# A change to a kernel

A Trainium2 kernel in raw Bass. Each change is traced through the code before it is run; then its result is given, and at the end why.

## The inputs

From the reference program:

~~~python
D_MODEL = 1024
BATCH = 1
SEQ = 256
DEPTH = 2
N_MIXERS = 2
PLE_DIM = 256
FFN_HIDDEN = ((8 * D_MODEL // 3 + 255) // 256) * 256
DA_HEADS = 8
DA_HEAD_DIM = D_MODEL // (2 * DA_HEADS)
Q_BLOCK = 128
NA_HEADS = 16
NA_HEAD_DIM = D_MODEL // NA_HEADS
GRID_W = 64
NA_KR = 8
NA_KC = 16
NORM_EPS = 1e-6
SUBLN_EPS = 1e-5
N_HEADS = 16
HEAD_DIM = D_MODEL // N_HEADS
HD = N_HEADS * HEAD_DIM
D_FF = ((8 * D_MODEL + 3 * 256 - 1) // (3 * 256)) * 256
BLOCK_Q = 128
N_A = DEPTH // 2
N_B = DEPTH - N_A
EPS = 1e-6
_drawn_inputs = setup_inputs
def setup_inputs(seed=0):
    out = dict(first_inputs(seed))
    for name, value in second_inputs(seed + 1).items():
        if name != "x":
            out[name + "_2"] = value
    return out
def setup_inputs(seed=0):
    import zlib
    import numpy as np
    out = dict(_drawn_inputs(seed))
    spreads = {}
    factors = {'norm_ple': 5.791,
     'da_lambda_k1': 8.0,
     'da_lambda_q2': 8.0,
     'na_b_qkv': 3.836,
     'attn_norm_g_2': 2.789,
     'shared_norm_g_2': 3.397,
     'shared_b_f_2': 5.372,
     'shared_k_norm_g_2': 8.0,
     'fox_q_norm_g_2': 8.0,
     'ple_norm_g_2': 8.0}
    for name, (base, spread) in spreads.items():
        noise = np.random.default_rng([zlib.crc32(name.encode()), seed]).standard_normal(out[name].shape)
        drawn = base * np.exp(spread * noise) if base else spread * noise
        out[name] = __import__('jax').numpy.asarray(drawn.astype(out[name].dtype))
    for name, factor in factors.items():
        out[name] = (out[name] * factor).astype(out[name].dtype)
    return out
~~~

## The kernel

This version passes the check below. Parts that the changes do not touch are left out, as marked.

~~~python
from contextlib import ExitStack
import math
import concourse.bass as bass
from concourse import mybir
F32 = mybir.dt.float32
F32R = mybir.dt.float32r
BF16 = mybir.dt.bfloat16
ALU = mybir.AluOpType
ACT = mybir.ActivationFunctionType
AX_X = mybir.AxisListType.X
P = 128
S = 256
T = S // P
D = 1024
KB = D // P
# ... lines 16 to 19 left out
HG = 4
L_DA, L_NA, L_SB, L_FX = range(4)
LAYERS = 4
SCALE = 0.125
LAM_INIT = 0.8 - 0.6 * math.exp(-0.3 * 0)
# ... lines 25 to 27 left out
RING = 6
AHEAD = RING - 2
# ... lines 30 to 32 left out
U_WO = U_QKV + HG * GROUP_UNITS
# ... lines 34 to 65 left out
def steps(tables, L, s):
    found = []
    for j in range(HG):
# ... lines 69 to 72 left out
def around_split(tables, L, s):
    before, after = [], []
    for j in range(HG):
# ... lines 76 to 80 left out
def keys(L, t):
    return P if L >= L_SB and t == 0 else S
def p_blocks(L, t):
    n = keys(L, t) // P
    if L == L_DA:
        return [(0, b, k) for b in range(2) for k in range(n)]
    return [(q, b, k) for q in range(2) for b in range(2) for k in range(n)]
def turn_events():
# ... lines 89 to 96 stand in the diff
                ev.append(("flogT", L))
            if L == L_FX and s == 4:
                ev.append(("fcum", L))
            for name, j in steps(PE_STEPS, L, s):
                if name == "turnqk":
                    ev += [("qk", L, j, t) for t in range(T)]
                elif name.startswith("turnp"):
                    t = int(name[-1])
                    ev += [("p", L, j, t, n) for n in range(len(p_blocks(L, t)) // 4)]
                elif name.startswith("pv"):
                    ev.append(("pv", L, j, int(name[-1])))
                elif name == "turno":
                    ev.append(("o", L, j))
            if s == U_GU0:
                ev += [("x", L, 1, q) for q in range(4)]
            if s == U_GU0 + 2:
                ev.append(("side", L))
            if U_FFN <= s < U_PROJ_A and (s - U_FFN) % 6 == 1:
                ev += [("g", L, (s - U_FFN) // 6, t) for t in range(T)]
            if s == U_PROJ_A:
                ev += [("g", L, NG - 1, t) for t in range(T)]
            if s == U_GATE:
                ev += [("x", L, 2, q) for q in range(4)]
    return ev
EV_LIST = turn_events()
EV = {x: n for n, x in enumerate(EV_LIST)}
# ... lines 123 to 128 left out
GAIN_SHARED, GAIN_SUB, GAIN_K, GAIN_Q, GAIN_ROWS = 96, 104, 105, 106, 107
def halves(q):
    return q // 2, q % 2
def unit_parts(L, s):
    if s < U_WO:
        b = s % GROUP_UNITS
        kv_gain = GAIN_SHARED if L == L_FX else GAIN_MIX[L]
        if b >= QK_UNITS:
            return [(256 * k, 256 * k + 256, kv_gain + 4 * (b - QK_UNITS) + k) for k in range(4)]
        if L == L_FX:
            return [(512 * k + 256 * x, 512 * k + 256 * x + 256, g + 2 * b + k)
                    for k in range(2) for x, g in enumerate((GAIN_MIX[L], GAIN_SHARED))]
        return [(512 * k, 512 * k + 512, GAIN_MIX[L] + 2 * b + k) for k in range(2)]
    if s < U_GU0:
        return [(0, 1024, GAIN_SUB if L == L_DA else None)]
    if s < U_PROJ_A:
        b = s - U_GU0 if s < U_FFN else (s - U_FFN) % 6
        if b < 4:
            return [(0, 512, GAIN_FFN[L] + 2 * b), (512, 1024, GAIN_FFN[L] + 2 * b + 1)]
        return [(0, 1024, None)]
    if s < U_GATE:
        return [(0, 1024, None)]
    return [(0, 1024, GAIN_PLE[L] + s - U_GATE)]
def build(nc, a, out):
    ctx = ExitStack()
    with ctx:
        def sb(name, shape, dt=F32):
            return ctx.enter_context(nc.sbuf_tensor(name, shape, dt))
        def ps(name, shape):
            return ctx.enter_context(nc.psum_tensor(name, shape, F32))
        def sem(name):
            return ctx.enter_context(nc.semaphore(name))
        raw = sb("raw", [P, RING, 1024])
        whi = sb("whi", [P, RING, 1024], F32R)
        wlo = sb("wlo", [P, RING, 1024], F32R)
        h = sb("h", [P, T, D])
        xhi = sb("xhi", [P, KB, S], F32R)
        xlo = sb("xlo", [P, KB, S], F32R)
        ohi = sb("ohi", [P, KB, S], F32R)
        olo = sb("olo", [P, KB, S], F32R)
        ghi = sb("ghi", [P, 2, S], F32R)
        glo = sb("glo", [P, 2, S], F32R)
        phi = sb("phi", [P, 2, S], F32R)
        plo = sb("plo", [P, 2, S], F32R)
        side = sb("side", [P, T, PD])
        qkv = sb("qkv", [P, 2, T, 768])
        qkT = sb("qkT", [P, 4, S])
        z = sb("z", [P, T, 1024])
        aT = sb("aT", [P, T, 1024])
        bias = sb("bias", [P, T, HG, 1024])
        o = sb("o", [P, T, 256])
        nab = sb("nab", [P, 2, 768])
        fin_gain = sb("fin_gain", [P, D])
        ident = sb("ident", [P, P])
        gain_rows = sb("gain_rows", [P, P])
        gain = sb("gain", [P, GAIN_ROWS])
# ... lines 185 to 191 stand in the diff
        lamc = sb("lamc", [P, T, 2])
        ss_o = sb("ss_o", [P, T, 2])
        r_o = sb("r_o", [P, T, 2])
        ss_h = sb("ss_h", [P, T, 8])
        r_h = sb("r_h", [P, T, 8])
        lam_in = sb("lam_in", [P, 4, 64])
        lam = sb("lam", [P, 4])
        strict = sb("strict", [P, S])
        incl = sb("incl", [P, P])
# ... lines 201 to 208 stand in the diff
        fT, nfcT = o[0:16, 0, :], o[0:16, 1, :]
        ones_sb, zeros_sb = sb("ones_sb", [P, 1]), sb("zeros_sb", [P, 1])
        dist = nab[:, :, 0:S]
        nfc = sb("nfc", [P, T, 16])
        rpb_rows = nab[0:120, 0, S:S + 62].rearrange("p (i c) -> p i c", i=2)
        rpb_back = nab[0:120, 1, S:S + 62].rearrange("p (i c) -> p i c", i=2)
        rpb_dram = nc.dram_tensor("rpb_scratch", (120, 2, 31), F32, kind="Internal").ap()
        nfc_dram = nc.dram_tensor("nfc_scratch", (16, S), F32, kind="Internal").ap()
        acc = [ps(f"acc{b}", [P, 512]) for b in range(4)]
        sc = ps("sc", [P, 2, 512])
        tb = [ps(f"turn{b}", [P, 512]) for b in range(2)]
        weights_in = [sem(f"weights_in{i}") for i in range(RING)]
        hi_done, lo_done, unit_done = sem("hi_done"), sem("lo_done"), sem("unit_done")
        acc_done = sem("acc_done")
        bank_out = [sem(f"bank_out{b}") for b in range(4)]
        gu_done, gu_out = sem("gu_done"), sem("gu_out")
        sig_done, gmid = sem("sig_done"), sem("gmid")
        gated = sem("gated")
        proj_out, gate_sig = sem("proj_out"), sem("gate_sig")
# ... lines 228 to 237 stand in the diff
                                                   sem("e_ready"))
        a_ready, sp_ready, arg_ready = sem("a_ready"), sem("sp_ready"), sem("arg_ready")
        so_ready, ro_ready = sem("so_ready"), sem("ro_ready")
        rpb_load, rpb_store = sem("rpb_load"), sem("rpb_store")
        bias_ready, rpb_in = sem("bias_ready"), sem("rpb_in")
# ... lines 243 to 249 stand in the diff
        out_ready, out_stored = sem("out_ready"), sem("out_stored")
        def acc_wait(eng, L, g, b, last):
            if g < HG:
                done, own = 2 * g + b // 2 + 1, b % 2 == 0
            else:
                done, own = 2 * HG + 3 * (g - HG) + b + 1, b < 3
            if own:
                eng.wait_ge(acc_done, (2 * HG + 3 * (GROUPS - HG)) * L + done)
            else:
                eng.wait_ge(unit_done, UNITS * L + last + 1)
        def wait_out(eng, e):
            eng.wait_ge(turn_out[e % 2], e // 2 + 1)
# ... lines 262 to 264 left out
        qkv_cols = [[(w, x * D) for x in range(3)] for w in (a["da_w_qkv"][0], a["na_w_qkv"][0], a["sb_w_qkv_2"][0])]
        qkv_cols.append([(a["fox_w_q_2"][0], 0), (a["shared_w_kvf_2"], 0), (a["shared_w_kvf_2"], D)])
# ... lines 267 to 277 left out
        def _(sp):
            def load(u, parts, turns=0):
                if not isinstance(turns, int) or u >= RING:
                    sp.wait_ge(lo_done, turns * 6 + (u - RING + 1))
                for dst, src, n in parts:
# ... lines 283 to 288 stand in the diff
                parts = []
                for sx, (w, off) in enumerate(((gate, 0), (up, at))):
                    src = w[2 * b * P:(2 * b + 2) * P, bass.ds(c0 + off, GC_COLS)]
                    parts.append((dst[:, sx], src.rearrange("(k p) c -> p k c", p=P), 1))
                return parts
            for L in range(LAYERS):
                base = UNITS * L
# ... lines 296 to 301 stand in the diff
                                  .rearrange("(k p) c -> p k c", p=P), 1) for x, (w, at) in enumerate((q_w, k_w))])
                    else:
                        w, at = v_w
                        v_rows = w[4 * (b - QK_UNITS) * P:4 * (b - QK_UNITS + 1) * P, at + j * 256:at + j * 256 + 256]
                        load(u, [(raw[:, u % RING, :].rearrange("p (k c) -> p k c", k=4),
                                  v_rows.rearrange("(k p) c -> p k c", p=P), 2)])
                for kb in range(KB):
                    u = base + U_WO + kb
                    load(u, [(raw[:, u % RING, :], rows(wo_w[L], kb, 0, D), 2)])
# ... lines 311 to 313 left out
                with sp.Fori(0, NG - 1) as i:
# ... lines 315 to 317 left out
                    for b in range(2):
                        u = base + U_FFN + 4 + b
                        src = down_w[L].rearrange("(g k p) c -> g k p c", k=2, p=P)[bass.ds(i, 1), b]
                        load(u, [(raw[:, u % RING, :], src.rearrange("g p c -> p (g c)"), 2)], i)
                def proj_parts(u, half):
                    dst = raw[:, u % RING, :].rearrange("p (k c) -> p k c", k=2)
                    return [(dst, proj_w[L][:, half * 512:half * 512 + 512].rearrange("(k p) c -> p k c", p=P), 2)]
# ... lines 325 to 334 left out
            for q in range(4):
                hf, t = halves(q)
                sp.wait_ge(bank_out[q], GROUPS * LAYERS)
                sp.dma_start(out[0, t * P:(t + 1) * P, hf * 512:hf * 512 + 512],
                             h[:, t, hf * 512:hf * 512 + 512]).then_inc(out_stored, 16)
            sp.wait_ge(out_stored, 64)
        @block.gpsimd
        def _(pool):
            links = [0]
            def link(ins):
                links[0] += 1
                ins.then_inc(pool_link, 1)
                pool.wait_ge(pool_link, links[0])
# ... lines 348 to 369 left out
            link(pool.memset(incl[:, :], 0.0))
            link(pool.affine_select(out=incl[:, :], in_=incl[:, :], compare_op=ALU.is_ge, fill=MASKED,
# ... lines 372 to 375 left out
            link(pool.tensor_scalar(rpb_back[:, :, :], rpb_rows[:, :, ::-1], 1.0, 1.0 / SCALE, ALU.mult, ALU.mult))
            pool.dma_start(rpb_dram[:, :, :], rpb_back[:, :, :]).then_inc(rpb_store, 16)
            link(pool.memset(window[:, :], 0.0))
            for r in range(2):
                w = window[64 * r:64 * r + 64]
                link(pool.affine_select(out=w[:, 0:48], in_=w[:, 0:48], compare_op=ALU.is_ge, fill=MASKED,
                                        base=8, pattern=[[1, 48]], channel_multiplier=-1))
                link(pool.affine_select(out=w[:, 16:64], in_=w[:, 16:64], compare_op=ALU.is_gt, fill=MASKED,
                                        base=8 - 16, pattern=[[-1, 48]], channel_multiplier=1))
            def rms(dst, src, n, width, eps, ready):
                link(pool.tensor_scalar(dst, src, 1.0 / width, eps, ALU.mult, ALU.add))
                pool.tensor_tensor(dst, dst, powm[:, 0:n], ALU.pow).then_inc(ready, 1)
            def norm(L, n):
                i = NORM[(L, n)] - 1
                pool.wait_ge(ss_ready, 2 * (i + 1))
                rms(rstd[:, i, :], ss[:, i, :], 2, D, EPS, rstd_ready)
            def load_side(L):
# ... lines 393 to 399 stand in the diff
                pool.tensor_tensor(dst[:, :, 0:P], src[:, :, 0:P], m, ALU.add)
                pool.tensor_tensor(src[:, :, P:S], src[:, :, P:S], m, ALU.add).then_inc(bias_ready, 1)
            def load_nab(j):
                src = a["na_b_qkv"].rearrange("a (s c) -> a s c", s=3)[:, :, j * 256:j * 256 + 256]
                pool.dma_start(nab[:, j % 2, :].rearrange("p (s c) -> p s c", s=3),
                               src.to_broadcast([P, 3, 256])).then_inc(nab_in[j % 2], 16)
            for L in range(LAYERS):
                load_side(L)
                norm(L, 0)
                if L == L_FX:
# ... lines 410 to 420 stand in the diff
                        if j >= 2:
                            pool.wait_ge(bank_out[3], GROUPS * L + j - 1)
                        load_nab(j)
                    for name, j in steps(PE_STEPS, L, s):
                        if L == L_FX and name == "evacqk":
# ... lines 426 to 433 stand in the diff
                            rms(r_o[:, t, :], ss_o[:, t, :], 2, 128, SUB_EPS, ro_ready)
                norm(L, 1)
                if L == L_DA:
                    pool.wait_ge(rpb_store, 16)
                    pool.wait_ge(z_ready, ATT[(L_DA, HG - 1, T - 1)])
                    for t in range(T):
                        for r2 in range(2):
                            for j in range(HG):
                                for x in range(4):
# ... lines 443 to 447 left out
                                    dst = bias[64 * r2:64 * r2 + 64, t, j, x * 256:x * 256 + 256]
                                    pool.dma_start(dst.rearrange("p (r c) -> p r c", c=64), src)\
                                        .then_inc(rpb_in, 16)
                    pool.wait_ge(rpb_in, 16 * 64)
                    for t in range(T):
                        b = bias[:, t, :, :].rearrange("p j (r c) -> p (j r) c", c=64)
                        pool.tensor_tensor(b, b, window[:, ::-1].unsqueeze(1).to_broadcast([P, 64, 64]), ALU.add)\
# ... lines 455 to 459 left out
        def _(act):
            links = [0]
            def link(ins):
# ... lines 463 to 492 stand in the diff
                    act.wait_ge(unit_done, turns * 6 + (u - RING + 1))
                for c0, c1, g in parts:
                    scale = 1.0 if g is None else gain[:, g:g + 1]
                    ins = act.activation(whi[:, u % RING, c0:c1], raw[:, u % RING, c0:c1], ACT.Copy, scale=scale)
                ins.then_inc(hi_done, 1)
            def split_ahead(L, s):
                u = UNITS * L + s + AHEAD
                if u < LAYERS * UNITS:
                    split(u, unit_parts(u // UNITS, u % UNITS))
# ... lines 502 to 508 left out
            def turn_x(L, n):
                for q in range(4):
                    hf, t = halves(q)
                    e = EV[("x", L, n, q)]
                    act.wait_ge(turned, e + 1)
                    act.activation(xhi[:, 4 * hf:4 * hf + 4, t * P:(t + 1) * P],
                                   tb[e % 2][:, :].rearrange("p (k c) -> p k c", k=4), ACT.Copy).then_inc(turn_hi, 1)
                norm(L, n)
            def attention(L, name, j):
# ... lines 518 to 533 left out
                elif name == "turnqk":
                    for t in range(T):
                        e = EV[("qk", L, j, t)]
                        act.wait_ge(turned, e + 1)
                        src = tb[e % 2][:, :].rearrange("p (k c) -> p k c", k=4)
                        dst = qkT[:, :, t * P:(t + 1) * P]
# ... lines 540 to 545 left out
                        ins.then_inc(turn_out[e % 2], 1)
                elif name.startswith("exp"):
# ... lines 548 to 552 left out
                    else:
# ... lines 554 to 557 left out
                        for x in range(4):
                            ins = act.activation(zt[:, x, :], zt[:, x, :], ACT.Exp, bias=mx[:, t, x:x + 1],
                                                 scale=-1.0, accum_out=sums[:, t, x:x + 1])
                        ins.then_inc(e_ready, 1)
                elif name.startswith("turnp"):
                    e = EV[("p", L, j, t, 0)]
                    act.wait_ge(turned, e + 1)
                    act.activation(aT[:, t, 0:512], tb[e % 2][:, :], ACT.Copy).then_inc(turn_out[e % 2], 1)
                elif name.startswith("pv"):
                    e = EV[("pv", L, j, t)]
                    if L == L_DA:
                        act.wait_ge(turned, e + 1)
                        for x in range(2):
                            ins = act.activation(aT[:, t, x * P:(x + 1) * P], tb[e % 2][:, x * P:(x + 1) * P], ACT.Square,
                                                 accum_out=ss_o[:, t, x:x + 1])
                        ins.then_inc(so_ready, 1)
                    if L == L_SB:
                        act.wait_ge(turned, e + 1)
                        act.activation(o[:, t, :], tb[e % 2][:, 0:256], ACT.Copy).then_inc(turn_out[e % 2], 1)
                elif name == "turno":
                    e = EV[("o", L, j)]
                    act.wait_ge(turned, e + 1)
                    act.activation(ohi[:, 2 * j:2 * j + 2, :], tb[e % 2][:, :].rearrange("p (k c) -> p k c", k=2),
                                   ACT.Copy).then_inc(turn_hi, 1)
# ... lines 582 to 588 stand in the diff
                base = UNITS * L
                for s in range(U_FFN):
                    if s == 0:
                        turn_x(L, 0)
                    if s == U_GU0:
                        turn_x(L, 1)
                    before, after = around_split(ACT_STEPS, L, s)
                    for name, j in before:
                        attention(L, name, j)
# ... lines 598 to 612 stand in the diff
                        act.activation(f2[:, :, :], f2[:, :, :], ACT.Ln, bias=1.0).then_inc(f_sp, 1)
                    if s == U_GU0 + 2:
                        e = EV[("side", L)]
                        act.wait_ge(turned, e + 1)
                        act.activation(phi[:, :, :], tb[e % 2][:, :].rearrange("p (k c) -> p k c", k=2), ACT.Copy)\
# ... lines 618 to 624 left out
                def ffn_body(i, peeled):
                    for b in range(6):
                        if b == 1:
                            for t in range(T):
                                e = EV[("g", L, 0, t)]
                                act.wait_ge(turned, i * 2 + (e + 1))
                                act.activation(ghi[:, :, t * P:(t + 1) * P],
                                               tb[e % 2][:, 0:256].rearrange("p (k c) -> p k c", k=2),
                                               ACT.Copy).then_inc(turn_hi, 1)
# ... lines 634 to 646 left out
                for s in range(U_PROJ_A, UNITS):
                    if s == U_PROJ_A:
                        for t in range(T):
                            e = EV[("g", L, NG - 1, t)]
                            act.wait_ge(turned, e + 1)
                            act.activation(ghi[:, :, t * P:(t + 1) * P],
                                           tb[e % 2][:, 0:256].rearrange("p (k c) -> p k c", k=2),
                                           ACT.Copy).then_inc(turn_hi, 1)
# ... lines 655 to 677 left out
        def _(dve):
            links = [0]
            def link(ins):
                links[0] += 1
                ins.then_inc(dve_link, 1)
                dve.wait_ge(dve_link, links[0])
            def split(u, parts, turns=0):
                dve.wait_ge(hi_done, turns * 6 + (u + 1))
                for c0, c1, g in parts:
                    w, hi, lo = (x[:, u % RING, c0:c1] for x in (raw, whi, wlo))
                    if g is None:
                        ins = dve.tensor_tensor(lo, w, hi.bitcast(F32), ALU.subtract)
                    else:
                        ins = dve.scalar_tensor_tensor(out=lo, in0=w, scalar=gain[:, g:g + 1],
                                                       in1=hi.bitcast(F32), op0=ALU.mult, op1=ALU.subtract)
                ins.then_inc(lo_done, 1)
# ... lines 694 to 697 left out
            def lo_half(label, lo, hi, src, e, turns=0, per=0):
                dve.wait_ge(turn_hi, turns * per + SPLIT[label])
                dve.tensor_tensor(lo, src, hi.bitcast(F32), ALU.subtract).then_inc(turn_out[e % 2], 1)
# ... lines 701 to 713 left out
            def scores(L, j, t):
# ... lines 715 to 719 left out
                elif L in (L_NA, L_SB):
                    dve.wait_ge(bias_ready, HG + T)
                elif L == L_FX:
                    dve.wait_ge(bias_ready, HG + T + j + 1)
                dve.wait_ge(scores_done, ATT[(L, j, t)])
                if L == L_SB:
                    m = strict[:, S - kk:S] if t == 0 else strict[:, :]
                    dve.scalar_tensor_tensor(out=zt, in0=src, scalar=SCALE, in1=m.unsqueeze(1).to_broadcast([P, 4, kk]),
                                             op0=ALU.mult, op1=ALU.add).then_inc(z_ready, 1)
# ... lines 729 to 737 left out
                if L == L_FX:
# ... lines 739 to 741 left out
                    dve.tensor_tensor(mx[:, t, :], mx[:, t, :], fq, ALU.subtract).then_inc(mx_ready, 1)
            def after_exp(L, j, t):
# ... lines 744 to 758 left out
                if L == L_DA:
                    link(dve.tensor_scalar(lamc[:, t, :], rsum[:, t, 2:4], lam[:, 1:2], None, ALU.mult))
                    for b in range(2):
                        e0, e1 = (z[:, t, q * 512 + b * 256:q * 512 + b * 256 + 256] for q in range(2))
                        link(dve.tensor_scalar(e1, e1, lamc[:, t, b:b + 1], None, ALU.mult))
                        ins = dve.scalar_tensor_tensor(out=e0, in0=e0, scalar=rsum[:, t, b:b + 1], in1=e1,
                                                       op0=ALU.mult, op1=ALU.add)
                    ins.then_inc(a_ready, 1)
            def attention(L, name, j):
                t = int(name[-1]) if name[-1] in "01" else 0
                B = j % 2
                if name in ("evacqk", "evacv"):
                    dve.wait_ge(rstd_ready, NORM[(L, 0)])
                    half, c0, c1 = (0, 0, 512) if name == "evacqk" else (1, 512, 768)
                    if L == L_NA:
                        dve.wait_ge(nab_in[B], 16 * (j // 2 + 1))
# ... lines 775 to 780 left out
                    elif half:
                        for t in range(T):
                            acc_wait(dve, L, j, 2 + t, GROUP_UNITS * (j + 1) - 1)
                            dve.tensor_scalar(qkv[:, B, t, c0:c1], acc[2 + t][:, 0:256], rs(L, 0, t), None,
                                              ALU.mult).then_inc(bank_out[2 + t], 1)
# ... lines 786 to 802 left out
                elif name.startswith("turnp"):
                    if ("p", L, j, t, 1) in EV:
                        e = EV[("p", L, j, t, 1)]
                        dve.wait_ge(turned, e + 1)
                        dve.tensor_copy(aT[:, t, 512:1024], tb[e % 2][:, :]).then_inc(turn_out[e % 2], 1)
                elif name.startswith("pv"):
                    e = EV[("pv", L, j, t)]
                    src = tb[e % 2]
                    if L == L_DA:
                        dve.wait_ge(ro_ready, 2 * j + t + 1)
                        dve.tensor_tensor(o[:, t, :].rearrange("p (x c) -> p x c", x=2),
                                          src[:, 0:256].rearrange("p (x c) -> p x c", x=2),
                                          r_o[:, t, :].unsqueeze(2).to_broadcast([P, 2, P]), ALU.mult)\
                            .then_inc(turn_out[e % 2], 1)
                    elif L != L_SB:
                        dve.wait_ge(turned, e + 1)
                        r = rsum[:, t, :].rearrange("p (q b) -> p b q", q=2)
                        dve.tensor_tensor(o[:, t, :].rearrange("p (b q c) -> p b q c", b=2, q=2),
                                          src[:, 0:256].rearrange("p (b q c) -> p b q c", b=2, q=2),
                                          r.unsqueeze(3).to_broadcast([P, 2, 2, 64]), ALU.mult)\
                            .then_inc(turn_out[e % 2], 1)
                elif name == "turno":
                    e = EV[("o", L, j)]
                    at = (slice(None), slice(2 * j, 2 * j + 2))
                    lo_half(("o", L, j), olo[at], ohi[at], tb[e % 2][:, :].rearrange("p (k c) -> p k c", k=2), e)
            def hidden(L, wait_base, turns=0, per=0):
                for t in range(T):
                    sg = aT[:, 0, t * 256:t * 256 + 256]
                    dve.wait_ge(sig_done, turns * per + (wait_base + t + 1))
                    dve.scalar_tensor_tensor(out=sg, in0=sc[:, t, 256:512], scalar=rs(L, 1, t), in1=sg,
                                             op0=ALU.mult, op1=ALU.mult).then_inc(gmid, 1)
                for t in range(T):
                    sg = aT[:, 0, t * 256:t * 256 + 256]
                    dve.wait_ge(gmid, turns * per + (wait_base + t + 1))
                    dve.scalar_tensor_tensor(out=aT[:, 1, t * 256:t * 256 + 256], in0=sc[:, t, 0:256],
                                             scalar=rs(L, 1, t), in1=sg, op0=ALU.mult, op1=ALU.mult)\
# ... lines 839 to 854 stand in the diff
                for s in range(U_FFN):
                    if s == 0:
                        turn_x(L, 0)
                    if s == U_GU0:
                        add_to_h(L, G_WO, U_GU0 - 1)
                        turn_x(L, 1)
                    before, after = around_split(DVE_STEPS, L, s)
                    for name, j in before:
                        attention(L, name, j)
                    split_ahead(L, s)
# ... lines 865 to 870 stand in the diff
                                                     in1=lam_in[:, 2 * i + 1, :], scale=1.0, scalar=0.0,
                                                     op0=ALU.mult, op1=ALU.add, accum_out=lam[:, i:i + 1])\
                                .then_inc(lam_dot, 1)
                    if L == L_DA and s == 3:
                        dve.wait_ge(lam_exp, 1)
                        link(dve.tensor_tensor(lam[:, 0:1], lam[:, 3:4], lam[:, 2:3], ALU.subtract))
                        link(dve.tensor_scalar(lam[:, 1:2], lam[:, 0:1], -LAM_INIT, None, ALU.add))
                    if L == L_SB and s == 1:
                        dst = wfg[:, :, :].rearrange("p k (j q b) -> p q (k j) b", q=2, b=2)
                        src = wf[:, :, :].rearrange("p k (j b q) -> p q (k j) b", q=2, b=2)
                        for kb in range(KB):
                            for q in range(2):
# ... lines 883 to 893 stand in the diff
                        dve.wait_ge(turned, e + 1)
                        bp = bf[:, :].rearrange("p (j b q) -> p q j b", q=2, b=2)
                        for t in range(T):
                            for q in range(2):
                                fd = f[:, t, :].rearrange("p (j q b) -> p q j b", q=2, b=2)[:, q]
                                fs = tb[e % 2][:, 16 * t:16 * t + 16].rearrange("p (j q b) -> p q j b", q=2, b=2)[:, q]
                                ins = dve.scalar_tensor_tensor(out=fd, in0=fs, scalar=rs(L, 0, t), in1=bp[:, q],
                                                               op0=ALU.mult, op1=ALU.add)
                        ins.then_inc(turn_out[e % 2], 1)
                    if L == L_FX and s == 2:
                        dve.wait_ge(f_sp, 1)
                        link(dve.tensor_scalar(f[:, :, :], f[:, :, :], 0.0, 1.0 / SCALE, ALU.min, ALU.mult))
                        dve.scalar_tensor_tensor(out=f2[:, :, :], in0=f2[:, :, :], scalar=1.0 / SCALE,
                                                 in1=f[:, :, :], op0=ALU.mult, op1=ALU.subtract).then_inc(f_ready, 1)
                    if L == L_FX and s == 3:
                        e = EV[("flogT", L)]
                        dve.wait_ge(turned, e + 1)
                        dve.tensor_copy(fT, tb[e % 2][0:16, 0:S]).then_inc(turn_out[e % 2], 1)
                        wait_out(dve, e)
                        dve.wait_ge(consts, 2)
                        dve.tensor_tensor_scan(nfcT, ones_sb[0:16, 0:1].to_broadcast([16, S]), fT, 0.0, ALU.mult, ALU.add)\
                            .then_inc(nfc_ready, 1)
                    if L == L_FX and s == 4:
                        e = EV[("fcum", L)]
                        dve.wait_ge(turned, e + 1)
                        ins = dve.tensor_scalar(nfc[:, :, :], tb[e % 2][:, 0:32].rearrange("p (t c) -> p t c", t=T),
                                                SCALE, None, ALU.mult)
                        ins.then_inc(turn_out[e % 2], 1)
# ... lines 922 to 957 left out
                for q in range(5):
                    if q < 4:
# ... lines 960 to 963 left out
                        dve.tensor_tensor(aT[:, t, c], aT[:, t, c], z[:, t, c], ALU.mult).then_inc(gated, 1)
# ... lines 965 to 969 left out
                if L == 1:
                    dve.wait_ge(rstd_ready, NORM[(1, 3)])
                    dve.wait_ge(misc_in, 16 * 7)
# ... lines 973 to 979 left out
        def _(pe):
            def use(e, turns=0):
                if e >= 2:
                    pe.wait_ge(turn_out[e % 2], turns + e // 2)
            def ready(u, turns=0):
                pe.wait_ge(lo_done, turns * 6 + (u + 1))
            def three(dst, xh, xl, wh, wl, first, last):
                pe.matmul(dst, xh, wh, start=first, stop=False)
                pe.matmul(dst, xh, wl, start=False, stop=False)
                return pe.matmul(dst, xl, wh, start=False, stop=last)
# ... lines 990 to 1019 left out
            def gu_unit(L, s, b, turns=0):
                u = UNITS * L + s
                ready(u, turns)
                for t in range(T):
                    if b == 0:
                        if s == U_GU0:
                            pe.wait_ge(z_ready, ATT[(L, HG - 1, T - 1)])
# ... lines 1027 to 1051 left out
            def turn(e, blocks, width=P):
                for n, src in enumerate(blocks):
                    rows, cols = src.shape[0], src.shape[1]
                    ins = pe.transpose(tb[e % 2][0:cols, n * rows:(n + 1) * rows], src, ident[0:rows, 0:rows])
                ins.then_inc(turned, 1)
# ... lines 1057 to 1063 left out
            def attention(L, name, j):
# ... lines 1065 to 1102 left out
                elif name.startswith("pv"):
# ... lines 1104 to 1111 left out
                    for n, (q, b, k) in enumerate(blocks):
                        w = P if L == L_DA else 64
                        c = b * P + (0 if L == L_DA else 64 * q)
                        ins = pe.matmul(tb[e % 2][:, c:c + w], aT[:, t, n * P:(n + 1) * P],
                                        qkv[:, B, k, 512 + c:512 + c + w], start=(k == 0), stop=(k == nk - 1))
                    ins.then_inc(turned, 1)
                elif name == "turno":
                    e = EV[("o", L, j)]
                    use(e)
                    for t in range(T):
                        wait_out(pe, EV[("pv", L, j, t)])
                    turn(e, [o[:, t, k * P:(k + 1) * P] for k in range(2) for t in range(T)])
            def turn_g(L, g, wait, turns=0):
                for t in range(T):
                    e = EV[("g", L, g, t)]
                    use(e, turns)
                    pe.wait_ge(gu_out, turns * 2 + (wait + t + 1))
                    turn(e, [aT[:, 1, t * 256 + k * P:t * 256 + (k + 1) * P] for k in range(2)])
            def down_unit(L, s, b, g, first, last, turns=0):
                if b == 0:
                    for t in range(T):
                        e = EV[("g", L, g, t)]
                        pe.wait_ge(turn_out[e % 2], turns + (e // 2 + 1))
# ... lines 1135 to 1149 stand in the diff
                        pe.wait_ge(bank_out[q], GROUPS * L)
                for s in range(U_FFN):
                    if s == 0:
# ... lines 1153 to 1158 stand in the diff
                        pe.wait_ge(wf_ready, 1)
                        wait_out(pe, EV[("x", L, 0, 2)])
                        wait_out(pe, EV[("x", L, 0, 3)])
# ... lines 1162 to 1169 stand in the diff
                        use(e)
                        pe.wait_ge(f_ready, 1)
                        turn(e, [f2[:, t, :] for t in range(T)])
                    if L == L_FX and s == 4:
                        e = EV[("fcum", L)]
                        use(e)
                        pe.wait_ge(nfc_ready, 1)
                        turn(e, [nfcT[:, t * P:(t + 1) * P] for t in range(T)])
                    for name, j in steps(PE_STEPS, L, s):
                        attention(L, name, j)
                    if s == U_GU0 + 2:
                        e = EV[("side", L)]
                        use(e)
                        pe.wait_ge(side_in, 16 * (L + 1))
                        turn(e, [side[:, t, k * P:(k + 1) * P] for k in range(2) for t in range(T)])
# ... lines 1185 to 1189 left out
                    elif s < U_GU0:
                        kb = s - U_WO
                        wait_out(pe, EV[("o", L, kb // 2)])
# ... lines 1193 to 1214 left out
                for kb in range(KB):
                    if kb in (0, 4):
                        for q in range(2):
                            wait_out(pe, EV[("x", L, 2, q + (2 if kb else 0))])
# ... lines 1219 to 1240 left out
~~~

## The check

Each version is built for the chip and then run in the instruction-level simulator with its race detector on. The run must end, and the outputs must be finite and agree with the reference within bounds. A version can fail by a data race, a semaphore race, a deadlock, NaN or inf, wrong values, a read of memory that it has not written, or a refusal by the build. The simulator fills memory that was never written with NaN and refuses most reads of bytes that still belong to an earlier tile. The race detector takes semaphore waits and drains, with what follows from them, as order. Queue order serves between TensorE's matmuls and transposes, except in the row-tile case below; on another engine it does not order a compute instruction's write after an earlier compute instruction's read, whatever the distance. It also counts as data races, when nothing orders them, two engines on one PSUM bank and 32-partition quadrant, reads included; two matmuls from different row tiles of one tiling mode into one bank and quadrant; and two Pool instructions in which different Q7 cores both read or both write the same 16 partitions, the cores being counted from each operand's start partition. A wait on an engine's compute instruction covers its earlier compute instructions. Most reads of SBUF or PSUM bytes last written under another tensor's name are refused, padding included.

## Change 1, to the kernel above

~~~diff
--- before.py
+++ after.py
@@ -89,8 +89,12 @@
     ev = []
     for L in range(LAYERS):
         for s in range(UNITS):
+            if s == 0 and L == 0:
+                ev.append(("gain", 0))
             if s == 0:
                 ev += [("x", L, 0, q) for q in range(4)]
+            if s == 1 and L == 0:
+                ev.append(("gain", 1))
             if L == L_FX and s == 1:
                 ev.append(("flog", L))
             if L == L_FX and s == 3:
@@ -185,7 +189,7 @@
         junk = sb("junk", [P, D], BF16)
         ss = sb("ss", [P, len(NORMS), T])
         rstd = sb("rstd", [P, len(NORMS), T])
-        powm = sb("powm", [P, 16])
+        powm = sb("powm", [P, 8])
         mx = sb("mx", [P, T, 4])
         sums = sb("sums", [P, T, 4])
         rsum = sb("rsum", [P, T, 4])
@@ -201,8 +205,6 @@
         window = sb("window", [P, 64])
         wf = sb("wf", [P, KB, 16])
         wfg = sb("wfg", [P, KB, 16])
-        wfhi = sb("wfhi", [P, KB, 16], F32R)
-        wflo = sb("wflo", [P, KB, 16], F32R)
         bf = sb("bf", [P, 16])
         f = sb("f", [P, T, 16])
         f2 = sb("f2", [P, T, 16])
@@ -228,10 +230,10 @@
         turned = sem("turned")
         turn_hi = sem("turn_hi")
         turn_out = [sem(f"turn_out{b}") for b in range(2)]
-        x_in, gains_in, side_in, misc_in, nab_in = (sem("x_in"), sem("gains_in"), sem("side_in"), sem("misc_in"),
+        x_in, gains_in, side_in, misc_in, nab_in = ([sem(f"x_in{t}") for t in range(T)], sem("gains_in"), sem("side_in"), sem("misc_in"),
                                                     [sem(f"nab_in{i}") for i in range(2)])
         first_gains_in = sem("first_gains_in")
-        gains_turned, gains_ready = sem("gains_turned"), sem("gains_ready")
+        gains_ready = sem("gains_ready")
         consts = sem("consts")
         ss_ready, rstd_ready, fin_ready = sem("ss_ready"), sem("rstd_ready"), sem("fin_ready")
         scores_done, z_ready, mx_ready, e_ready = (sem("scores_done"), sem("z_ready"), sem("mx_ready"),
@@ -243,7 +245,7 @@
         sq_ready, sh_ready, rh_ready, qk_ready = (sem("sq_ready"), sem("sh_ready"), sem("rh_ready"),
                                                   sem("qk_ready"))
         lam_dot, lam_exp = sem("lam_dot"), sem("lam_exp")
-        wf_g, wf_hi, wf_ready = sem("wf_g"), sem("wf_hi"), sem("wf_ready")
+        wf_ready = sem("wf_ready")
         f_ready, f_sp, nfc_ready, nfc_store, nfc_load = (sem("f_ready"), sem("f_sp"), sem("nfc_ready"),
                                                          sem("nfc_store"), sem("nfc_load"))
         act_link, dve_link, pool_link = sem("act_link"), sem("dve_link"), sem("pool_link")
@@ -283,6 +285,27 @@
                     sp.dma_start(dst, src).then_inc(weights_in[u % RING], 16 * n)
             def rows(w, kb, c0, c1):
                 return w[kb * P:(kb + 1) * P, c0:c1]
+            def load_misc():
+                vecs = [("norm_ffn", 16, 16), ("norm_ple", 32, 16), ("attn_norm_g_2", 48, 16),
+                        ("ffn_norm_g_2", 64, 16), ("ple_norm_g_2", 80, 16)]
+                for name, r, n in vecs:
+                    sp.dma_start(gain_rows[r:r + n, :], a[name].rearrange("l (k p) -> (l k) p", p=P))\
+                        .then_inc(gains_in, 16)
+                sp.dma_start(gain_rows[96:104, :], a["shared_norm_g_2"].rearrange("(k p) -> k p", p=P))\
+                    .then_inc(gains_in, 16)
+                sp.dma_start(gain_rows[104:105, :], a["da_subln"]).then_inc(gains_in, 16)
+                for i in range(2):
+                    sp.dma_start(gain_rows[105:106, 64 * i:64 * i + 64],
+                                  a["shared_k_norm_g_2"].rearrange("(a p) -> a p", a=1)).then_inc(gains_in, 16)
+                    sp.dma_start(gain_rows[106:107, 64 * i:64 * i + 64], a["fox_q_norm_g_2"]).then_inc(gains_in, 16)
+                for i, name in enumerate(("da_lambda_q1", "da_lambda_k1", "da_lambda_q2", "da_lambda_k2")):
+                    sp.dma_start(lam_in[:, i, :], a[name].to_broadcast([P, 64])).then_inc(misc_in, 16)
+                sp.dma_start(fin_gain[:, :], a["norm_final"].rearrange("(a p) -> a p", a=1).to_broadcast([P, D]))\
+                    .then_inc(misc_in, 16)
+                sp.dma_start(wf[:, :, :], a["shared_w_kvf_2"][:, 2 * D:2 * D + 16].rearrange("(k p) c -> p k c", p=P))\
+                    .then_inc(misc_in, 16)
+                sp.dma_start(bf[:, :], a["shared_b_f_2"].rearrange("(a p) -> a p", a=1).to_broadcast([P, 16]))\
+                    .then_inc(misc_in, 16)
             def gu_parts(L, u, b, c0):
                 gate, up, at = gate_up(L)
                 dst = raw[:, u % RING, :].rearrange("p (k s c) -> p s k c", k=2, s=2)
@@ -296,6 +319,8 @@
                 q_w, k_w, v_w = qkv_cols[L]
                 for s in range(U_QKV, U_WO):
                     u, j, b = base + s, s // GROUP_UNITS, s % GROUP_UNITS
+                    if u == RING:
+                        load_misc()
                     if b < QK_UNITS:
                         dst = raw[:, u % RING, :].rearrange("p (k s c) -> p s k c", k=2, s=2)
                         load(u, [(dst[:, x], w[2 * b * P:(2 * b + 2) * P, at + j * 256:at + j * 256 + 256]
@@ -393,7 +418,11 @@
                 if L:
                     pool.wait_ge(turned, EV[("side", L - 1)] + 1)
                 pool.dma_start(side[:, :, :], side_x[L].rearrange("(t p) c -> p t c", p=P)).then_inc(side_in, 16)
+            def forget_load(j):
+                pool.dma_start(bias[:, 1, j, :], nfc_dram[4 * j:4 * j + 4, :].rearrange("h (a c) -> a (h c)", a=1)
+                               .to_broadcast([P, 4 * S])).then_inc(nfc_load, 16)
             def forget_bias(j):
+                pool.wait_ge(nfc_load, 16 * (j + 1))
                 src = bias[:, 1, j, :].rearrange("p (x c) -> p x c", c=S)
                 dst = bias[:, 0, j, :].rearrange("p (x c) -> p x c", c=S)
                 m = incl[:, :].unsqueeze(1).to_broadcast([P, 4, P])
@@ -410,11 +439,7 @@
                     pool.wait_ge(nfc_ready, 1)
                     pool.dma_start(nfc_dram[:, :], nfcT).then_inc(nfc_store, 16)
                     pool.wait_ge(nfc_store, 16)
-                    pool.dma_start(bias[:, 1, :, :].rearrange("p j c -> p (j c)"),
-                                   nfc_dram.rearrange("h (a c) -> a (h c)", a=1).to_broadcast([P, 16 * S]))\
-                        .then_inc(nfc_load, 16)
-                    pool.wait_ge(nfc_load, 16)
-                    forget_bias(0)
+                    forget_load(0)
                 for s in range(U_GU0):
                     if L == L_NA and s < U_WO and s % GROUP_UNITS == 0:
                         j = s // GROUP_UNITS
@@ -426,8 +451,10 @@
                             for t in range(T):
                                 pool.wait_ge(sh_ready, 2 * j + t + 1)
                                 rms(r_h[:, t, :], ss_h[:, t, :], 8, 64, EPS, rh_ready)
-                            if j + 1 < HG:
-                                forget_bias(j + 1)
+                            for n in ([0, 1] if j == 0 else [j + 1] if j + 1 < HG else []):
+                                forget_bias(n)
+                                if n + 1 < HG:
+                                    forget_load(n + 1)
                         if L == L_DA and name.startswith("pv"):
                             t = int(name[-1])
                             pool.wait_ge(so_ready, 2 * j + t + 1)
@@ -463,30 +490,10 @@
                 links[0] += 1
                 ins.then_inc(act_link, 1)
                 act.wait_ge(act_link, links[0])
-            for t in range(T):
-                act.dma_start(h[:, t, :], a["x"][0, t * P:(t + 1) * P, :]).then_inc(x_in, 16)
             act.dma_start(gain_rows[0:16, :], a["norm_mix"].rearrange("l (k p) -> (l k) p", p=P))\
                 .then_inc(first_gains_in, 16)
-            vecs = [("norm_ffn", 16, 16), ("norm_ple", 32, 16), ("attn_norm_g_2", 48, 16),
-                    ("ffn_norm_g_2", 64, 16), ("ple_norm_g_2", 80, 16)]
-            for name, r, n in vecs:
-                act.dma_start(gain_rows[r:r + n, :], a[name].rearrange("l (k p) -> (l k) p", p=P))\
-                    .then_inc(gains_in, 16)
-            act.dma_start(gain_rows[96:104, :], a["shared_norm_g_2"].rearrange("(k p) -> k p", p=P))\
-                .then_inc(gains_in, 16)
-            act.dma_start(gain_rows[104:105, :], a["da_subln"]).then_inc(gains_in, 16)
-            for i in range(2):
-                act.dma_start(gain_rows[105:106, 64 * i:64 * i + 64],
-                              a["shared_k_norm_g_2"].rearrange("(a p) -> a p", a=1)).then_inc(gains_in, 16)
-                act.dma_start(gain_rows[106:107, 64 * i:64 * i + 64], a["fox_q_norm_g_2"]).then_inc(gains_in, 16)
-            for i, name in enumerate(("da_lambda_q1", "da_lambda_k1", "da_lambda_q2", "da_lambda_k2")):
-                act.dma_start(lam_in[:, i, :], a[name].to_broadcast([P, 64])).then_inc(misc_in, 16)
-            act.dma_start(fin_gain[:, :], a["norm_final"].rearrange("(a p) -> a p", a=1).to_broadcast([P, D]))\
-                .then_inc(misc_in, 16)
-            act.dma_start(wf[:, :, :], a["shared_w_kvf_2"][:, 2 * D:2 * D + 16].rearrange("(k p) c -> p k c", p=P))\
-                .then_inc(misc_in, 16)
-            act.dma_start(bf[:, :], a["shared_b_f_2"].rearrange("(a p) -> a p", a=1).to_broadcast([P, 16]))\
-                .then_inc(misc_in, 16)
+            for t in range(T):
+                act.dma_start(h[:, t, :], a["x"][0, t * P:(t + 1) * P, :]).then_inc(x_in[t], 16)
             def split(u, parts, turns=0):
                 act.wait_ge(weights_in[u % RING], turns * 32 + 32 * (u // RING + 1))
                 if not isinstance(turns, int) or u >= RING:
@@ -582,7 +589,7 @@
             def hidden_sig(L, t, g):
                 act.activation(aT[:, 0, t * 256:t * 256 + 256], sc[:, t, 0:256], ACT.Sigmoid, scale=rs(L, 1, t))\
                     .then_inc(sig_done, 1)
-            act.wait_ge(gains_ready, 1)
+            wait_out(act, EV[("gain", 0)])
             for u in range(AHEAD):
                 split(u, unit_parts(0, u))
             for L in range(LAYERS):
@@ -598,15 +605,13 @@
                     split_ahead(L, s)
                     for name, j in after:
                         attention(L, name, j)
-                    if L == L_DA and s == 0:
-                        act.wait_ge(gains_ready, 2)
+                    if L == L_DA and s == 1:
+                        wait_out(act, EV[("gain", 1)])
+                        act.wait_ge(gains_ready, 1)
                     if L == L_DA and s == 2:
                         act.wait_ge(lam_dot, 2)
                         act.activation(lam[:, 2:4], lam[:, 0:2], ACT.Exp).then_inc(lam_exp, 1)
-                    if L == L_SB and s == 2:
-                        act.wait_ge(wf_g, 1)
-                        act.activation(wfhi[:, :, :], wfg[:, :, :], ACT.Copy).then_inc(wf_hi, 1)
-                    if L == L_FX and s == 2:
+                    if L == L_FX and s == 1:
                         wait_out(act, EV[("flog", L)])
                         link(act.activation(f2[:, :, :], f[:, :, :], ACT.Abs))
                         link(act.activation(f2[:, :, :], f2[:, :, :], ACT.Exp, scale=-1.0))
@@ -839,16 +844,10 @@
                         .then_inc(gu_out, 1)
             link(dve.memset(zeros_sb[:, :], 0.0))
             dve.memset(ones_sb[:, :], 1.0).then_inc(consts, 1)
-            dve.wait_ge(gains_turned, 1)
-            dve.tensor_copy(gain[:, 0:16], tb[0][:, 0:16]).then_inc(gains_ready, 1)
-            dve.wait_ge(gains_ready, 1)
-            split(0, unit_parts(0, 0))
-            dve.wait_ge(gains_turned, 2)
-            link(dve.tensor_copy(gain[:, 16:GAIN_ROWS], tb[1][:, 16:GAIN_ROWS]))
-            dve.tensor_scalar(gain[:, GAIN_SUB:GAIN_SUB + 1], gain[:, GAIN_SUB:GAIN_SUB + 1], 1.0 - LAM_INIT, None,
-                              ALU.mult).then_inc(gains_ready, 1)
-            dve.wait_ge(gains_ready, 2)
-            for u in range(1, AHEAD):
+            dve.wait_ge(turned, EV[("gain", 0)] + 1)
+            dve.tensor_copy(gain[:, 0:16], tb[0][:, 0:16]).then_inc(turn_out[0], 1)
+            wait_out(dve, EV[("gain", 0)])
+            for u in range(AHEAD):
                 split(u, unit_parts(0, u))
             for L in range(LAYERS):
                 base = UNITS * L
@@ -865,6 +864,13 @@
                     for name, j in after:
                         attention(L, name, j)
                     if L == L_DA and s == 1:
+                        e = EV[("gain", 1)]
+                        dve.wait_ge(turned, e + 1)
+                        dve.tensor_copy(gain[:, 16:GAIN_ROWS], tb[e % 2][:, 16:GAIN_ROWS]).then_inc(turn_out[e % 2], 1)
+                        wait_out(dve, e)
+                        dve.tensor_scalar(gain[:, GAIN_SUB:GAIN_SUB + 1], gain[:, GAIN_SUB:GAIN_SUB + 1],
+                                          1.0 - LAM_INIT, None, ALU.mult).then_inc(gains_ready, 1)
+                        dve.wait_ge(gains_ready, 1)
                         dve.wait_ge(misc_in, 16 * 7)
                         for i in range(2):
                             dve.tensor_tensor_reduce(out=lam_in[:, 2 * i, :], in0=lam_in[:, 2 * i, :],
@@ -883,11 +889,7 @@
                                 gg = gain[:, GAIN_SHARED + kb:GAIN_SHARED + kb + 1]
                                 ins = dve.tensor_scalar(dst[:, q, 4 * kb:4 * kb + 4], src[:, q, 4 * kb:4 * kb + 4],
                                                         gg, None, ALU.mult)
-                        ins.then_inc(wf_g, 1)
-                    if L == L_SB and s == 3:
-                        dve.wait_ge(wf_hi, 1)
-                        dve.tensor_tensor(wflo[:, :, :], wfg[:, :, :], wfhi[:, :, :].bitcast(F32), ALU.subtract)\
-                            .then_inc(wf_ready, 1)
+                        ins.then_inc(wf_ready, 1)
                     if L == L_FX and s == 1:
                         e = EV[("flog", L)]
                         dve.wait_ge(rstd_ready, NORM[(L, 0)])
@@ -1135,15 +1137,11 @@
                 wide_unit(L, s, b, ghi, glo, first, last, G_DOWN, [(0, 512), (512, 1024)], turns)
             pe.wait_ge(consts, 2)
             pe.wait_ge(first_gains_in, 16)
-            pe.transpose(tb[0][:, 0:16], gain_rows[0:16, :], ident[0:16, 0:16]).then_inc(gains_turned, 1)
-            pe.wait_ge(gains_in, 16 * 11)
-            pe.transpose(tb[1][:, 0:GAIN_ROWS], gain_rows[0:GAIN_ROWS, :], ident[0:GAIN_ROWS, 0:GAIN_ROWS])\
-                .then_inc(gains_turned, 1)
-            pe.wait_ge(gains_ready, 2)
+            turn(EV[("gain", 0)], [gain_rows[0:16, :]])
             for L in range(LAYERS):
                 def h_start(q):
                     if L == 0:
-                        pe.wait_ge(x_in, 32)
+                        pe.wait_ge(x_in[q % 2], 16)
                     elif L == 2:
                         pe.wait_ge(fin_ready, q + 1)
                     else:
@@ -1153,6 +1151,10 @@
                         turn_x(L, 0, h_start)
                     if s == U_GU0:
                         turn_x(L, 1, lambda q: pe.wait_ge(bank_out[q], GROUPS * L + G_WO + 1))
+                    if L == L_DA and s == 1:
+                        use(EV[("gain", 1)])
+                        pe.wait_ge(gains_in, 16 * 9)
+                        turn(EV[("gain", 1)], [gain_rows[0:GAIN_ROWS, :]])
                     if L == L_FX and s == 1:
                         e = EV[("flog", L)]
                         use(e)
@@ -1162,8 +1164,10 @@
                         for t in range(T):
                             for kb in range(KB):
                                 c = slice(t * P, (t + 1) * P)
-                                ins = three(tb[e % 2][:, 16 * t:16 * t + 16], xhi[:, kb, c], xlo[:, kb, c],
-                                            wfhi[:, kb, :], wflo[:, kb, :], kb == 0, kb == KB - 1)
+                                dst = tb[e % 2][:, 16 * t:16 * t + 16]
+                                pe.matmul(dst, xhi[:, kb, c].bitcast(F32), wfg[:, kb, :], start=kb == 0, stop=False)
+                                ins = pe.matmul(dst, xlo[:, kb, c].bitcast(F32), wfg[:, kb, :], start=False,
+                                                stop=kb == KB - 1)
                         ins.then_inc(turned, 1)
                     if L == L_FX and s == 3:
                         e = EV[("flogT", L)]
~~~

### Trace

1. The hunks, in the diff's order.
   - `turn_events`: adds events `("gain", 0)` and `("gain", 1)`, which shifts every later event number by 1 or 2.
   - `powm`: [P, 16] becomes [P, 8].
   - `wfhi` and `wflo` are removed.
   - Semaphores: `x_in` becomes a list of two; `gains_turned`, `wf_g` and `wf_hi` go.
   - SP: `load_misc()` issues the late gain rows and misc vectors at `u == RING`.
   - Pool: `forget_load(j)` loads one quarter of `bias[:, 1]`, and `forget_bias` waits `nfc_load`.
   - ACT: start-up DMAs are reordered or moved; waits become `wait_out` on the gain events; the softplus moves from s == 2 to s == 1.
   - DVE: gain copies go through `turn_out`; `wf_ready` comes directly from the `wfg` writes.
   - PE: gain turns use `tb`, `x_in[q % 2]` is waited, and the forget-gate matmuls read fp32 operands.

2. Event numbers. L = 0, s = 0 gives gain0 = 0 and x(q) = 1..4; s = 1 gives gain1 = 5 before any attention step. PE emits gain0 before the layer loop, then `turn_x(L, 0, h_start)`, then gain1 at s == 1 ahead of `steps(...)`. The order matches, so `turned` counts agree. Both banks see a consistent alternation: e = 0 in `tb[0]`, e = 1 in `tb[1]`, e = 5 in `tb[1]`. DVE's `tb[0][:, 0:16]` is the right bank. `SPLIT` is computed in lines left out.

3. Bank reuse. x(1) is e = 2 and waits `turn_out[0] >= 1`, which the DVE copy of gain0 increments. Gain1 does `use(5)`, so it waits `turn_out[1] >= 2`, supplied by e = 1 and e = 3. DVE then raises it to 3, and `wait_out` asks 5//2 + 1 = 3. The loops advance by two events, and two were added before them, so parity is kept. This closes.

4. Shapes. Gain0 turns [16, 128] into `tb[0][0:128, 0:16]`. Gain1 turns [107, 128] into `tb[1][0:128, 0:107]`, and DVE reads 16:107. Every column read is written. DVE's scaling of `GAIN_SUB` follows `wait_out(dve, e)`, so the same-engine hazard is covered.

5. Are gains above 15 needed before gain1? Units 0 to 3 are split up front and unit 4 at s = 0; with L = 0 these use `GAIN_MIX[0]`, whose printed companion copy covers columns 0:16. The exact table is left out. ACT waits `gains_ready` 1 at s == 1, well before the first `GAIN_SUB` unit. No printed conflict.

6. Deadlock around `load_misc`? SP issues units 0..5 first; at u = 6 it calls `load_misc()` before `load(6)` waits on anything. PE's `gains_in` wait for gain1 therefore depends only on DMAs that are issued unconditionally. ACT and DVE waits at s == 1 come after the split of unit 5. No cycle.

7. Counts of the moved DMAs. `misc_in`: four lambda vectors, `fin_gain`, `wf` and `bf` make 7, and DVE waits `16 * 7`. That agrees. `gains_in`: `vecs` has five entries, 5; `shared_norm_g_2`, 6; `da_subln`, 7; then `for i in range(2)` issues two DMAs per trip, 9 after i = 0 and 11 after i = 1. The total is 11 × 16 = 176. The removed PE wait was `16 * 11`. The new one is `pe.wait_ge(gains_in, 16 * 9)`, that is 144.

8. Can anything else complete that wait? The next line is `turn(EV[("gain", 1)], [gain_rows[0:GAIN_ROWS, :]])`, with GAIN_ROWS = 107, so rows 105 and 106 are read in full. The last two DMAs write `gain_rows[105:106, 64:128]` and `gain_rows[106:107, 64:128]`. No other semaphore covers them: `first_gains_in` counts only rows 0:16, and `misc_in` is waited by DVE, after this turn's result. Could SP's issue order make 144 mean the first nine? The Trainium skill on DMA says completion is not FIFO per issuing engine, and that two in-flight DMAs sharing a semaphore let a later one's early increments fill an earlier one's count. The eleven are in flight together with no wait between them. So 144 can be reached from different sets of increments: full sums of any nine, or partial sums of all eleven. The wait identifies no set of transfers.

9. What follows from step 8? First, the wait itself is met by different increments, a semaphore race. Second, the PE read of `gain_rows` is unordered with at least two of the writes. The wait comes before the read, and the ambiguity exists on every schedule because 176 can be in flight against 144. Actual values may well land in time: PE reaches s == 1 only after unit 0 has run, so NaN from unwritten bytes is less likely.

10. `x_in`. Each `x_in[t]` receives one DMA of 16, and `halves(q)` gives t = q % 2, matching `x_in[q % 2]`. PE waits both through q = 0 and 1; ACT's `turn_x` reaches `norm` only after the fourth `turned`. Closed.

11. `forget_load`. Load 0 is issued after `nfc_store`. At j = 0, bias(0) waits 16, load 1 goes out, bias(1) waits 32, load 2 goes out. At j = 1, bias(2) waits 48 and load 3 goes out; at j = 2, bias(3) waits 64. Each load follows the wait for the former, so each count has one meaning. `bias_ready` still rises once per j in order, matching `HG + T + j + 1`.

12. Forget gate. `wfg` is written whole by DVE at L_SB, with the final write carrying `wf_ready`; PE waits it. Stationary and moving operands are both F32. The two t groups run one after the other in `tb`, so the second `start` cannot disturb an open group. ACT's softplus at s == 1 waits flog's `turn_out`, which DVE raises at its own s == 1; PE's flog turn precedes its unit 1. No cycle, and DVE's `f_sp` wait at s == 2 still covers `f2`.

13. `powm[:, 0:n]`: printed n are 2 and 8, inside 8 columns. Closed for printed uses.

14. Weighing. The one fault found is the `16 * 9` wait for eleven DMAs. It is met first as a wait that different increments can satisfy; the data race on rows 105 and 106 of `gain_rows` follows at the transpose and is the second possibility. The forecast is a semaphore race.

Verdict before the run: it fails with a semaphore race (chance of passing: 4 in 100).

### Result

The version failed with a semaphore race.

~~~text
SemaphoreRace: PE (I-4993) waits for semaphore $127 gains_in >= 144, which can be met by SP (I-62) (incremented it to 16), SP (I-63) (incremented it to 32), SP (I-64) (incremented it to 48), SP (I-65) (incremented it to 64), SP (I-66) (incremented it to 80), SP (I-67) (incremented it to 96), SP (I-68) (incremented it to 112), SP (I-69) (incremented it to 128), SP (I-70) (incremented it to 144) and also by SP (I-64) (incremented it to 48), SP (I-65) (incremented it to 64), SP (I-66) (incremented it to 80), SP (I-67) (incremented it to 96), SP (I-68) (incremented it to 112), SP (I-69) (incremented it to 128), SP (I-70) (incremented it to 144), SP (I-71) (incremented it to 160), SP (I-72) (incremented it to 176): on hardware the wait may pass after either.
~~~

## Trying a fix

Steps 7 and 8 found it: PE I-4993 waits for gains_in >= 144, while SP I-62 to I-72 are eleven increments of 16, so I-62 to I-70 or I-64 to I-72 can meet it. Only 16 * 11 = 176 needs them all; the repair restores that count.

~~~diff
--- before.py
+++ after.py
@@ -1154,5 +1154,5 @@
                     if L == L_DA and s == 1:
                         use(EV[("gain", 1)])
-                        pe.wait_ge(gains_in, 16 * 9)
+                        pe.wait_ge(gains_in, 16 * 11)
                         turn(EV[("gain", 1)], [gain_rows[0:GAIN_ROWS, :]])
                     if L == L_FX and s == 1:
~~~

With eleven DMAs of 16 each, 176 is the full sum, so one set of increments meets the wait and all of rows 16 to 106 have landed before the gain1 transpose. No DMA increments the semaphore later, and SP issues all eleven before its first ring wait, so no deadlock is added. The remaining risk is a second fault hidden behind this one, in the event numbering, the forget loads or the fp32 forget gate; the trace closed these as far as printed. Chance of passing: 88 in 100.

The patched version passed the check.

The passing run confirms that 176 closes the race and that no second fault hid behind it in this check; the version was not run on a chip. The patch cures the fault with one number, adds no more order than the read of all the rows needs, and gives up no part of the change. No other printed wait shows the same slip. The other hunks passed together, so none is proven alone.

## Why change 1 failed

A wait on a semaphore shared by DMAs in flight together identifies them only when its count needs every one of their increments. The rule comes from the way DMAs complete: the Trainium skill on DMA engines says that completions are not FIFO and that DMAs sharing a semaphore can fill each other's count. Before the change, `pe.wait_ge(gains_in, 16 * 11)` stood ahead of the transpose.

A chip can be harmed, since the transpose may read rows that have not landed. How often stale rows would be read is not run.

The trace in hindsight. The forecast was right, by the real cause. Step 7 decided it with the recount and step 8 with the shared semaphore; both hold, and the message confirms the alternative sets. Steps 2, 5 and 13 rested in part on left-out lines: `SPLIT`, the gain table and the other `powm` uses. The patched version passed with all the rest of the change in place, which settles those doubts for the check. The second fault named, the unordered read of rows 105 and 106, is absent there, since the wait of 176 covers all eleven writes.

To carry over. When a block of DMAs that share one semaphore is moved and its wait is rewritten, recount the increments, loop trips included: a wait that can be met without one of the transfers in flight together identifies none of them.
